# A change to a kernel

A Trainium2 kernel in raw Bass. Each change is traced through the code before it is run; then its result is given, and at the end why.

## The inputs

From the reference program:

~~~python
D_MODEL = 1024
BATCH = 1
SEQ = 256
DEPTH = 2
N_MIXERS = 2
N_HGRN_LAYERS = (DEPTH + 1) // 2
N_DSA_LAYERS = DEPTH // 2
HGRN_EXPAND = 128
HGRN_HEADS = D_MODEL // HGRN_EXPAND
HGRN_DK = HGRN_EXPAND
HGRN_DV = D_MODEL // HGRN_HEADS
HGRN_CHUNK = 32
ATT_HEADS = 16
ATT_HEAD_DIM = D_MODEL // ATT_HEADS
ATT_KV_HEADS = 2
ATT_GROUP = ATT_HEADS // ATT_KV_HEADS
IDX_HEADS = 8
IDX_HEAD_DIM = 64
TOPK_MAX = 256
Q_BLOCK = 128
DSA_SPLITS = (ATT_HEADS * ATT_HEAD_DIM, ATT_KV_HEADS * ATT_HEAD_DIM, ATT_KV_HEADS * ATT_HEAD_DIM,
              IDX_HEADS * IDX_HEAD_DIM, IDX_HEAD_DIM, IDX_HEADS)
DSA_IN_WIDTH = sum(DSA_SPLITS)
REL_BUCKETS = 32
REL_MAX_DIST = 128
D_FF = 2816
CONV_WIDTH = 3
EPS = 1e-6
NEG_BIG = -1e30
TINY = 1e-30
N_EVEN = (DEPTH + 1) // 2
N_ODD = DEPTH // 2
N_NORMS = 6
D_FF_2 = ((8 * D_MODEL // 3 + 127) // 128) * 128
FFN_RES = 0.5
SB_HEADS = 8
SB_HEAD_DIM = 64
SB_WIDTH = SB_HEADS * SB_HEAD_DIM
SB_BLOCK = 128
CONV_CH = D_MODEL // 2
def setup_inputs(seed=0):
    out = dict(first_inputs(seed))
    for name, value in second_inputs(seed + 1).items():
        if name != "x":
            out[name + "_2"] = value
    return out
def setup_inputs(seed=0):
    import zlib
    import numpy as np
    out = dict(_drawn_inputs(seed))
    spreads = {}
    factors = {'gla_b_gate_2': 8.0}
    for name, (base, spread) in spreads.items():
        noise = np.random.default_rng([zlib.crc32(name.encode()), seed]).standard_normal(out[name].shape)
        drawn = base * np.exp(spread * noise) if base else spread * noise
        out[name] = __import__('jax').numpy.asarray(drawn.astype(out[name].dtype))
    for name, factor in factors.items():
        out[name] = (out[name] * factor).astype(out[name].dtype)
    return out
~~~

## The kernel

This version passes the check below. Parts that the changes do not touch are left out, as marked.

~~~python
from contextlib import ExitStack
import math
import numpy as np
import concourse.bass as bass
from concourse import mybir
F32 = mybir.dt.float32
F32R = mybir.dt.float32r
BF16 = mybir.dt.bfloat16
U8 = mybir.dt.uint8
ALU = mybir.AluOpType
ACT = mybir.ActivationFunctionType
AX_X = mybir.AxisListType.X
P = 128
D = 1024
SEQ = 256
NTB = SEQ // P
NK = D // P
FF = 2816
SLAB = 256
NF = FF // SLAB
RING = 4
EPS = 1e-6
NEG_BIG = -1e30
TAKEN = -3e38
# ... lines 25 to 28 left out
ATT_HEADS = 16
IDX_HEADS = 8
# ... lines 31 to 38 left out
DISTS = 3 * P
IDENT, CAUSAL, STRICT, TRI, ONES, ONEHOT, ZEROS = 0, 128, 256, 384, 512, 640, 1024
CONST_COLS = ZEROS + 512
# ... lines 42 to 44 left out
    row, col = i[:, None], i[None, :]
# ... lines 46 to 59 left out
        same = row // (2 * m) == col // (2 * m)
# ... lines 61 to 65 left out
    def __call__(self, sem, more=1):
# ... lines 67 to 72 left out
    def take(self, slot, dmas=1):
# ... lines 74 to 80 left out
def build(nc, A, out):
    with ExitStack() as ctx:
        def sb(name, shape, dt=F32):
            return ctx.enter_context(nc.sbuf_tensor(name, shape, dt))
        def sem(name):
            return ctx.enter_context(nc.semaphore(name))
# ... lines 87 to 90 left out
        x_hi = sb("x_hi", [P, NK, SEQ], F32R)
        x_lo = sb("x_lo", [P, NK, SEQ], F32R)
        xn = sb("xn", [P, NTB, D])
        g_hi = sb("g_hi", [P, 2, SEQ], F32R)
        g_lo = sb("g_lo", [P, 2, SEQ], F32R)
        const = sb("const", [P, CONST_COLS])
        level_mask = sb("level_mask", [P, len(LEVELS), P], U8)
        cols = sb("cols", [P, 640])
        small = sb("small", [P, 160])
        arena = sb("arena", [P, 16384])
        ps = ctx.enter_context(nc.psum_tensor("ps", [P, 8, 512], F32))
        bias_dram = nc.dram_tensor("bias_rows", (ATT_HEADS, P, DISTS), F32, kind="Internal").ap()
        ident = const[:, IDENT:IDENT + P]
# ... lines 104 to 106 left out
        std = small[:, 4:6]
        rstd = small[:, 6:8]
        head_ssq = small[:, 8:24]
        head_ms = small[:, 24:40]
        head_std = small[:, 40:56]
        head_rstd = small[:, 56:72]
        lb = small[:, 72:80]
        one_minus_lb = small[:, 80:88]
# ... lines 115 to 124 stand in the diff
        ln_rstd = small[:, 146:148]
        def words(a, n):
            return arena[:, a:a + n]
        proj = words(0, 16 * 512).rearrange("p (s n) -> p s n", n=512)
        ff_c = words(0, 1024).rearrange("p (b g t) -> p b g t", b=2, g=2)
        ff_s = words(1024, 512).rearrange("p (b t) -> p b t", b=2)
        ff_g = words(1536, 512).rearrange("p (b t) -> p b t", b=2)
        gain_row = words(15360, 1024)
        bias_x = words(8192, 16 * 256).rearrange("p (h c) -> p h c", h=ATT_HEADS)
# ... lines 134 to 160 left out
        bias_vec = words(15488, DISTS)
# ... lines 162 to 173 left out
        bias_vec_done, bias_vec_copied, bias_out, bias_in = (
            sem("bias_vec_done"), sem("bias_vec_copied"), sem("bias_out"), sem("bias_in"))
# ... lines 176 to 178 left out
        xn_ready, turned, x_hi_done, x_ready = sem("xn_ready"), sem("turned"), sem("x_hi_done"), sem("x_ready")
        proj_free = [sem(f"proj_free{s}") for s in range(RING)]
# ... lines 181 to 190 left out
        act_step = sem("act_step")
        la_gate, la_ln_in, la_ln, la_k = sem("la_gate"), sem("la_ln_in"), sem("la_ln"), sem("la_k")
        la_diff, la_exp, la_factors, la_scores = sem("la_diff"), sem("la_exp"), sem("la_factors"), sem("la_scores")
        la_masked, la_cross = sem("la_masked"), sem("la_cross")
        la_out, la_sq, la_ms, la_std, la_silu = sem("la_out"), sem("la_sq"), sem("la_ms"), sem("la_std"), sem("la_silu")
# ... lines 196 to 204 stand in the diff
            sem("cv_sig"), sem("cv_pad"), sem("cv_tap"), sem("cv_turn"), sem("cv_ms"), sem("cv_std"), sem("cv_norm"),
            sem("cv_back"), sem("cv_silu"))
        stored = sem("stored")
        block = ctx.enter_context(nc.Block())
        def col_slab(w, c0, n=SLAB):
            return w[:, bass.ds(c0, n)].rearrange("(c p) n -> p c n", p=P)
        def row_slab(w, r0):
            return w[bass.ds(r0, SLAB), :].rearrange("(c p) n -> p c n", p=P)
        def raw_cols(s, a=0, n=SLAB):
            return raw[s][:, :].rearrange("p (c n) -> p c n", c=NK)[:, :, a:a + n]
# ... lines 215 to 221 left out
        dsa_in, dsa_out = A["dsa_w_in"][0], A["dsa_w_out"][0]
        hyb_in, hyb_out = A["hyb_w_in_2"][0], A["hyb_w_out_2"][0]
        gla_in, gla_out = A["gla_w_in_2"][0], A["gla_w_out_2"][0]
        DSA_K, DSA_V, DSA_QI, DSA_KI, DSA_W = 1024, 1152, 1280, 1792, 1856
# ... lines 226 to 231 left out
        def gla_views():
            return dict(
                q=words(0, 1024), k=words(1024, 1024), v=proj[:, 4:8, :], gate=words(4096, 2048),
                x=words(6656, 1024), f=words(6656, 1024), b=words(8704, 1024), e=words(9728, 1024),
                qt=words(10752, 1024), kt=xn[:, 0, :], scores=words(12800, 1024), cross=words(13824, 512),
                sq=[words(6656, 1024), words(7680, 1024)], rank=proj[0:GATE_RANK, 12, 0:SEQ])
        def dsa_views():
            return dict(
# ... lines 240 to 246 stand in the diff
        def hyb_views():
            return dict(
                q=words(0, 1024).rearrange("p (c t) -> p c t", t=SEQ), k_all=words(1024, 1024),
                k=words(1024, 1024).rearrange("p (c t) -> p c t", t=SEQ),
                u=words(2048, 1024).rearrange("p (c t) -> p c t", t=SEQ), gate=words(3072, 1024),
                v=proj[:, 8:10, :], pad=words(5120, 4 * (SEQ + CONV_TAPS - 1)).rearrange("p (c t) -> p c t", c=4),
                co=words(6400, 1024).rearrange("p (c t) -> p c t", t=SEQ), cs=words(7424, 1024).rearrange("p (c t) -> p c t", t=SEQ),
# ... lines 254 to 262 left out
        def _(sp):
            ring = Uses()
            def load(slot, pieces):
                u, _ = ring.take(slot, len(pieces))
                sp.wait_ge(slab_ready[slot], u + 1)
                for dst, src in pieces:
                    sp.dma_start(dst, src).then_inc(raw_full[slot], 16)
            def load_four_columns(w, c0, n, stride=RING * SLAB):
                with sp.Fori(0, n) as i:
                    for s in range(RING):
                        sp.wait_ge(slab_ready[s], i + (ring.uses[s] + 1))
                        sp.dma_start(raw_cols(s), col_slab(w, i * stride + (c0 + s * SLAB))).then_inc(raw_full[s], 16)
# ... lines 275 to 279 left out
            def load_ffn(f):
# ... lines 281 to 283 left out
                with sp.Fori(0, NF - 1) as i:
                    sp.wait_ge(slab_ready[0], i + (ring.uses[0] + 1))
                    sp.dma_start(raw_cols(0), col_slab(up, i * SLAB + SLAB)).then_inc(raw_full[0], 16)
                    sp.wait_ge(slab_ready[1], i + (ring.uses[1] + 1))
                    sp.dma_start(raw_cols(1), col_slab(up, i * SLAB + (FF + SLAB))).then_inc(raw_full[1], 16)
                    sp.wait_ge(slab_ready[2], i + (ring.uses[2] + 1))
                    sp.dma_start(raw_rows(2), row_slab(down, i * SLAB)).then_inc(raw_full[2], 16)
                for s in range(3):
                    ring.skip(s, NF - 1)
                load(3, [(raw_rows(3), row_slab(down, (NF - 1) * SLAB))])
# ... lines 294 to 308 stand in the diff
            load_four_columns(hyb_in, 0, 2, stride=6 * SLAB)
            for s in range(2):
                load(s, [(raw_cols(s), col_slab(hyb_in, 4 * SLAB + s * SLAB))])
            load_out(hyb_out)
            load_ffn(3)
            load_ffn(4)
            load(2, [(raw_cols(2, 0, GATE_RANK), col_slab(gla_in, 12 * SLAB, GATE_RANK))])
# ... lines 316 to 322 left out
        def _(pool):
            ring = Uses()
            def low(slot, u):
                pool.wait_ge(hi_done[slot], u + 1)
                pool.tensor_tensor(w_lo[slot][:, :], raw[slot][:, :], w_hi[slot][:, :].bitcast(F32), ALU.subtract)\
                    .then_inc(slab_ready[slot], 1)
            def low_one(slot):
                u, _ = ring.take(slot)
                low(slot, u)
            def low_four(n):
                with pool.Fori(0, n) as i:
                    for s in range(RING):
                        low(s, i + ring.uses[s])
                for s in range(RING):
                    ring.skip(s, n)
# ... lines 338 to 346 left out
            low_four(3)
            pool.wait_ge(la_gate, 1)
            for hd in range(HG_HEADS):
                k = hgrn_views()["k"][:, hd * SEQ:hd * SEQ + SEQ]
                ins = pool.tensor_scalar(k, k, one_minus_lb[:, hd:hd + 1], None, ALU.mult)
            ins.then_inc(la_k, 1)
            low_four(2)
# ... lines 354 to 360 stand in the diff
            low_one(0)
            low_one(1)
            low_four(1)
            low_ffn()
            low_ffn()
            low_one(2)
            low_four(4)
            low_ffn()
        @block.scalar
        def _(act):
            ring, want = Uses(), Tally()
            consts = 0
            products_done = 4
            made = [0] * RING
            def fetch(dst, src):
                nonlocal consts
                act.dma_start(dst, src).then_inc(const_in, 16)
                consts += 16
            def link(ins):
                ins.then_inc(act_step, 1)
                act.wait_ge(act_step, want(act_step))
            def high(slot, u, full):
                act.wait_ge(raw_full[slot], full)
                act.wait_ge(slab_used[slot], u + 1)
                act.activation(w_hi[slot][:, :], raw[slot][:, :], ACT.Copy).then_inc(hi_done[slot], 1)
            def high_one(slot, dmas=1):
                high(slot, *ring.take(slot, dmas))
            def high_four(n):
                with act.Fori(0, n) as i:
                    for s in range(RING):
                        high(s, i + ring.uses[s], i * 16 + (ring.dmas[s] + 16))
                for s in range(RING):
                    ring.skip(s, n)
# ... lines 394 to 402 stand in the diff
                for tb in range(NTB):
                    ready(tb)
                    act.activation(xn[:, tb, :], src(tb), ACT.Square, accum_out=ssq[:, tb:tb + 1]).then_inc(rms_sq, 1)
                    act.wait_ge(rms_ms, want(rms_ms))
                    act.activation(std[:, tb:tb + 1], ms[:, tb:tb + 1], ACT.Sqrt).then_inc(rms_std, 1)
            def rms_residual(updates):
                rms(lambda tb: h[:, tb, :], lambda tb: act.wait_ge(h_ready, 2 * updates - 1 + tb) if updates else None)
            def split_turned(gains):
                for c in range(NK):
                    if c % 2 == 0:
                        act.wait_ge(turned, want(turned))
                    act.activation(x_hi[:, c, :], ps[:, 4 + c // 2, c % 2 * SEQ:c % 2 * SEQ + SEQ], ACT.Copy,
                                   scale=gains[c]).then_inc(x_hi_done, 1)
# ... lines 416 to 427 left out
            def ffn(conv, f_conv, f):
# ... lines 429 to 436 left out
                def start_gate(b, i):
                    up_done(b, i)
                    bank = ps[:, 4 + b, :]
                    if conv:
                        for g in range(2):
                            c = i * 2 + (row_of["ffn_conv_w"] + f_conv * 132 + 88 + g * 22 + b)
                            cb = i * 2 + (row_of["ffn_conv_b"] + f_conv * 44 + g * 22 + b)
                            ins = act.activation(ff_c[:, b, g, :], bank[:, g * SEQ:g * SEQ + SEQ], ACT.Identity,
                                                 bias=cols[:, bass.ds(cb, 1)], scale=cols[:, bass.ds(c, 1)])
                        ins.then_inc(conv_in[b], 1)
                    else:
                        act.activation(ff_s[:, b, :], bank[:, 0:SEQ], ACT.Silu).then_inc(silu_done[b], 1)
# ... lines 449 to 451 left out
                def split(b, i):
# ... lines 453 to 455 left out
                    act.activation(g_hi[:, b, :], ff_g[:, b, :], ACT.Copy).then_inc(gt_hi[b], 1)
# ... lines 457 to 484 left out
            high_one(0)
            act.wait_ge(const_in, consts)
            act.wait_ge(rows_turned, 1)
            act.activation(cols[:, 0:n_rows], ps[:, 0:2, :].rearrange("p b n -> p (b n)")[:, 0:n_rows], ACT.Copy).then_inc(cols_ready, 1)
# ... lines 489 to 495 stand in the diff
            for s in range(1, RING):
                high_one(s)
            def linear_attention(H, slabs):
                for n, m in enumerate(LEVELS + [P]):
                    for half in halves(la["e"], m):
                        act.wait_ge(la_diff, want(la_diff))
                        act.activation(half, half, ACT.Exp).then_inc(la_exp, 1)
# ... lines 503 to 508 left out
                for tb in range(NTB):
                    act.wait_ge(la_out, want(la_out))
                    act.activation(la["sq"][tb], ps[:, 2 * tb:2 * tb + 2, :].rearrange("p b n -> p (b n)"), ACT.Square)\
                        .then_inc(la_sq, 1)
                    act.wait_ge(la_ms, want(la_ms))
                    at = tb * H
                    act.activation(head_std[:, at:at + H], head_ms[:, at:at + H], ACT.Sqrt).then_inc(la_std, 1)
# ... lines 516 to 522 left out
            for s in range(RING):
                evacuate(s, proj[:, 8 + s, :])
                high_one(s)
                if s == 0:
                    act.wait_ge(la_ln_in, 1)
                    act.activation(la["f"], la["f"], ACT.Ln)
                    act.activation(la["ln2"], la["ln2"], ACT.Ln, scale=1.0 / LN_EDGE).then_inc(la_ln, 1)
            linear_attention(HG_HEADS, {min(2 * s + 2, 7): [(s, proj[:, 12 + s, :])] for s in range(RING)})
            split_turned([col("hgrn_gate_norm")] * NK)
            high_one(0)
            high_one(1)
            norm("ffn_norm", 0, 1)
            ffn(True, 0, 0)
            act.wait_ge(bias_out, 16)
# ... lines 537 to 570 stand in the diff
                if n >= 2:
                    act.wait_ge(at_pv, n - 1)
                act.activation(dsa["pt"][:, n % 2, 0:S], ps[:, 2 + n % 2, 0:S], ACT.Copy).then_inc(at_pt, 1)
            for n in range(UNITS + 2):
                if n < UNITS:
# ... lines 576 to 585 stand in the diff
            ffn(True, 1, 1)
            def fetch_gain(src):
                act.dma_start(gain_row, src.unsqueeze(0).broadcast_to([P, D])).then_inc(gain_in, 16)
            def pre(l, g, updates):
                norm("norm_g_2", l * 6 + g, updates)
            high_one(0)
            high_one(1)
# ... lines 593 to 595 left out
            for l in range(2):
# ... lines 597 to 611 left out
                if l == 0:
# ... lines 613 to 623 left out
                    def stick_exp(hd):
# ... lines 625 to 629 left out
                        act.activation(hyb["l"][:, hd % 2, :], hyb["l"][:, hd % 2, :], ACT.Ln, bias=1.0).then_inc(sb_ln, 1)
                    def stick_weights(hd):
# ... lines 632 to 634 left out
                        act.activation(hyb["w"][:, hd % 2, :], ps[:, hd % 4, 0:3 * P], ACT.Exp).then_inc(sb_w, 1)
# ... lines 636 to 641 left out
                    for b in range(2):
                        act.activation(x_hi[:, 2 * b:2 * b + 2, :].rearrange("p c t -> p (c t)"), ps[:, 4 + b, :], ACT.Copy)\
                            .then_inc(x_hi_done, 1)
                    act.wait_ge(cv_ms, 1)
                    act.activation(ln_std, ln_mv.rearrange("p (b s) -> p b s", s=2)[:, :, 1], ACT.Sqrt).then_inc(cv_std, 1)
                    for c in range(4):
                        act.wait_ge(cv_back, c // 2 + 1)
                        act.activation(hyb["cs"][:, c, :], ps[:, 2 + c // 2, c % 2 * SEQ:c % 2 * SEQ + SEQ], ACT.Silu,
                                       bias=col("conv_ln_b_2", c), scale=col("conv_ln_g_2", c)).then_inc(cv_silu, 1)
# ... lines 651 to 685 left out
        def _(dve):
            used, made, want = [0] * RING, [0] * RING, Tally()
# ... lines 688 to 690 left out
            def link(ins):
                ins.then_inc(dve_step, 1)
                dve.wait_ge(dve_step, want(dve_step))
            def flat(bank, n=1):
                return ps[:, bank:bank + n, :].rearrange("p b n -> p (b n)")
            def copy_product(s, at, parts=(P, 512), scale=1.0):
                used[s] += 1
                made[s] += 1
                dve.wait_ge(slab_used[s], used[s] + 1)
                dst, src = arena[0:parts[0], at:at + parts[1]], ps[0:parts[0], 4 + s, 0:parts[1]]
                dve.tensor_scalar(dst, src, scale, None, ALU.mult).then_inc(proj_free[s], 1)
            def copy_products(n, at):
                for j in range(n):
                    copy_product(j % RING, at + j * 512)
# ... lines 705 to 721 left out
            def split_turned(gains):
                for c in range(NK):
                    if c % 2 == 0:
                        dve.wait_ge(x_hi_done, want(x_hi_done, 2))
                    dve.scalar_tensor_tensor(x_lo[:, c, :], ps[:, 4 + c // 2, c % 2 * SEQ:c % 2 * SEQ + SEQ], gains[c],
                                             x_hi[:, c, :].bitcast(F32), ALU.mult, ALU.subtract).then_inc(x_ready, 1)
# ... lines 728 to 751 left out
            def ffn(conv, f_conv, f):
                q0 = f * NF
                def body(i, last):
                    if conv:
                        for b in range(2):
                            bank = ps[:, 4 + b, :]
                            def tap(g, k):
                                shift = 2 - k
                                c = i * 2 + (row_of["ffn_conv_w"] + f_conv * 132 + k * 44 + g * 22 + b)
                                dst = ff_c[:, b, g, shift:SEQ]
# ... lines 762 to 790 left out
            def linear_attention(la, H, dv, gains):
                q, k, qt, kt, b, e = la["q"], la["k"], la["qt"], la["kt"], la["b"], la["e"]
                scores = la["scores"]
                banks = H // 2
# ... lines 795 to 811 left out
                for n in range(banks):
                    dve.wait_ge(la_scores, want(la_scores))
                    ins = dve.tensor_tensor(by_head(scores, n), by_head(flat(n), 0),
                                            ident.unsqueeze(1).broadcast_to([P, 4, P]), ALU.mult)
                ins.then_inc(la_masked, 1)
                for n, m in enumerate(levels):
# ... lines 818 to 821 left out
                    if n + 1 < len(levels):
                        differences(n + 1)
                        mask = level_mask[:, n, :].rearrange("p (n two m) -> p n two m", two=2, m=m)[:, :, 1, :]
                        mask = mask.unsqueeze(1).broadcast_to([P, 8, P // (2 * m), m])
                        dve.wait_ge(la_masked, want(la_masked))
                        for bank in range(H // 4):
                            dve.wait_ge(la_scores, want(la_scores))
                            at = scores[:, bank * 1024:bank * 1024 + 1024]\
# ... lines 830 to 834 left out
                dve.wait_ge(la_factors, want(la_factors, 2))
                dve.wait_ge(la_scores, want(la_scores, H // 4))
                dve.tensor_copy(la["cross"][:, 0:H * P], flat(2, H // 4)).then_inc(la_cross, 1)
                gate = la["gate"].rearrange("p (s n) -> p s n", n=512)
                for tb in range(NTB):
                    a, z = tb * H, tb * H + H
                    dve.wait_ge(la_sq, want(la_sq))
                    link(dve.tensor_reduce(head_ssq[:, a:z], la["sq"][tb].rearrange("p (h d) -> p h d", d=dv), AX_X, ALU.add))
                    dve.tensor_scalar(head_ms[:, a:z], head_ssq[:, a:z], 1.0 / dv, EPS, ALU.mult, ALU.add).then_inc(la_ms, 1)
                    dve.wait_ge(la_std, want(la_std))
                    link(dve.reciprocal(head_rstd[:, a:z], head_std[:, a:z]))
                    if tb == 0:
                        dve.wait_ge(la_silu, want(la_silu))
                    for hd in range(H):
                        c = hd * dv
                        ins = dve.scalar_tensor_tensor(
                            xn[:, tb, c:c + dv], ps[:, 2 * tb + c // 512, c % 512:c % 512 + dv], head_rstd[:, a + hd:a + hd + 1],
                            gate[:, c // SLAB, tb * SLAB + c % SLAB:tb * SLAB + c % SLAB + dv], ALU.mult, ALU.mult)
                    ins.then_inc(xn_ready, 1)
                split_turned(gains)
            def low_of_banks(n):
                for b in range(n):
                    dve.wait_ge(x_hi_done, want(x_hi_done))
                    dve.tensor_tensor(x_lo[:, 2 * b:2 * b + 2, :].rearrange("p c t -> p (c t)"), ps[:, 4 + b, :],
                                      x_hi[:, 2 * b:2 * b + 2, :].bitcast(F32).rearrange("p c t -> p (c t)"), ALU.subtract)\
                        .then_inc(x_ready, 1)
            for s in range(RING):
                dve.sem_inc(slab_ready[s], 1)
                dve.sem_inc(slab_used[s], 1)
                dve.sem_inc(proj_free[s], 1)
# ... lines 865 to 869 left out
            dve.tensor_tensor(lb_a, lb_col, lb_col, ALU.subtract).then_inc(lb_step, 1)
# ... lines 871 to 889 left out
            dve.tensor_tensor(la["f"], la["f"], la["ln2"], ALU.add).then_inc(la_q, 1)
            dve.wait_ge(la_q, 1)
            dve.wait_ge(bias_out, 16)
            linear_attention(la, HG_HEADS, P, [col("hgrn_gate_norm")] * NK)
            out_used()
            add_product()
            norm("ffn_norm", 0)
            ffn(True, 0, 0)
# ... lines 898 to 923 stand in the diff
                    link(dve.max(top8, src))
# ... lines 925 to 956 stand in the diff
            ffn(True, 1, 1)
            add_product()
            dve.wait_ge(gain_in, want(gain_in, 16))
            for tb in range(NTB):
                r = inverse_rms(tb)
                dve.scalar_tensor_tensor(h[:, tb, :], h[:, tb, :], r, gain_row, ALU.mult, ALU.mult)\
                    .then_inc(h_ready, 1)
            for l in range(2):
# ... lines 965 to 968 left out
                if l == 0:
# ... lines 970 to 974 left out
                    dve.tensor_scalar(hyb["k_all"], hyb["k_all"], 64 ** -0.5, None, ALU.mult).then_inc(sb_k, 1)
# ... lines 976 to 980 left out
                    def convolve(n):
                        for _ in range(n):
# ... lines 983 to 985 left out
                            src, dst, w = hyb["pad"][:, c, k:k + SEQ], hyb["co"][:, c, :], col("conv_dw_w_2", k * 4 + c)
                            if k == 0:
                                dve.tensor_scalar(dst, src, w, col("conv_dw_b_2", c), ALU.mult, ALU.add).then_inc(cv_tap, 1)
                            else:
                                dve.wait_ge(cv_tap, want(cv_tap))
                                dve.scalar_tensor_tensor(dst, src, w, dst, ALU.mult, ALU.add).then_inc(cv_tap, 1)
                    def stick_softplus(hd):
# ... lines 993 to 995 left out
                        dve.scalar_tensor_tensor(hyb["sp"][:, hd % 2, :], ps[:, hd % 4, 0:3 * P], 0.0, hyb["l"][:, hd % 2, :],
                                                 ALU.max, ALU.add).then_inc(sb_sp, 1)
# ... lines 998 to 1011 left out
                    dve.tensor_scalar(var, var, EPS, None, ALU.add).then_inc(cv_ms, 1)
                    dve.wait_ge(cv_std, 1)
                    link(dve.reciprocal(ln_rstd, ln_std))
                    for tb in range(NTB):
                        dve.tensor_scalar(xn[:, tb, 0:512], ps[:, 6 + tb, :], ln_mv[:, 2 * tb:2 * tb + 1], ln_rstd[:, tb:tb + 1],
                                          ALU.subtract, ALU.mult).then_inc(cv_norm, 1)
                    for c in range(4):
                        dve.wait_ge(x_hi_done, want(x_hi_done))
# ... lines 1020 to 1045 left out
        def _(pe):
            used, made, want = [0] * RING, [0] * RING, Tally()
# ... lines 1048 to 1056 left out
            def features(s, bank, a, n, at, fresh=None):
                for k in range(NK):
                    if fresh is not None:
                        pe.wait_ge(x_ready, fresh + max(k + 1, 2 * (bank - 4) + 2))
                    ins = three(ps[0:n, bank, at:at + SEQ], weights(s, k * SLAB + a, n), acts(k), k == 0, k == NK - 1)
                return ins
            def tokens(s, bank, a, n, at, blocks=range(NTB)):
                for tb in blocks:
                    for k in range(NK):
                        ins = three(ps[:, bank, at + tb * n:at + tb * n + n], acts(k, tb * P, P), weights(s, k * SLAB + a, n),
                                    k == 0, k == NK - 1)
                return ins
            def feature_slab(s, fresh=None):
# ... lines 1070 to 1073 left out
            def project_four(how, n, fresh=None):
                with pe.Fori(0, n) as i:
                    for s in range(RING):
                        pe.wait_ge(slab_ready[s], i + (used[s] + 2))
                        pe.wait_ge(proj_free[s], i + (made[s] + 1))
                        (how(s) if s or fresh is None else how(s, fresh)).then_inc(slab_used[s], 1)
                for s in range(RING):
                    used[s] += n
                    made[s] += n
# ... lines 1083 to 1087 left out
            def project(how, s):
                begin(s)
                how(s).then_inc(slab_used[s], 1)
# ... lines 1091 to 1099 left out
            def x_new():
                return want(x_ready, NK) - NK
            def x_split(n=NK):
                pe.wait_ge(x_ready, want(x_ready, n))
            def turn():
                for tb in range(NTB):
                    pe.wait_ge(xn_ready, want(xn_ready))
                    for c in range(NK):
                        at = c % 2 * SEQ + tb * P
                        ins = pe.transpose(ps[:, 4 + c // 2, at:at + P], xn[:, tb, c * P:c * P + P], ident)
                        if tb == NTB - 1 and c % 2 == 1:
                            ins.then_inc(turned, 1)
            def project_out(fresh=None):
                for s in range(RING):
                    pe.wait_ge(slab_ready[s], used[s] + 2)
                    for tb in range(NTB):
                        for kk in range(2):
                            k = 2 * s + kk
                            if fresh is not None and tb == 0:
                                pe.wait_ge(x_ready, fresh + k + 1)
                            for half in range(2):
                                ins = three(ps[:, 2 * tb + half, :], acts(k, tb * P, P), weights(s, kk * D + half * 512, 512),
                                            k == 0, k == NK - 1)
                        if s == RING - 1 and tb == 0:
                            ins.then_inc(half_done, 1)
                    ins.then_inc(slab_used[s], 1)
                    used[s] += 1
            def ffn(f):
# ... lines 1128 to 1131 left out
                def up(i, ahead):
                    pe.wait_ge(slab_ready[0], i + (used[0] + 2 + ahead))
                    fresh = None if ahead else x_new()
# ... lines 1135 to 1161 left out
            def linear_attention(la, H, dv, between):
# ... lines 1163 to 1172 left out
                for n, m in enumerate(LEVELS):
                    between(n)
                    pe.wait_ge(la_factors, want(la_factors, 2))
# ... lines 1176 to 1179 left out
                def outputs(tb):
                    for hd in range(H):
# ... lines 1182 to 1184 left out
                        ins = pe.matmul(o, la["scores"][:, n * P:n * P + P], v_of(la, tb, hd, dv), start=True, stop=tb == 0,
                                        skip_group_check=True)
                        if tb == 1:
                            ins = pe.matmul(o, la["cross"][:, hd * P:hd * P + P], v_of(la, 0, hd, dv), start=False, stop=True,
                                            skip_group_check=True)
                    ins.then_inc(la_out, 1)
                pe.wait_ge(la_masked, want(la_masked, 1 + len(LEVELS)))
                all_copied()
                outputs(0)
                pe.wait_ge(la_factors, want(la_factors, 2))
# ... lines 1195 to 1197 left out
                pe.wait_ge(la_cross, want(la_cross))
# ... lines 1199 to 1209 left out
            project_four(token_slab, 1)
            la = hgrn_views()
            pe.wait_ge(la_q, 1)
            pe.wait_ge(la_k, 1)
            linear_attention(la, HG_HEADS, P, lambda n: half_token_slab(n // 2, n % 2))
            turn()
            project_out(x_new())
# ... lines 1217 to 1245 stand in the diff
                a = hd % 2 * 64
# ... lines 1247 to 1259 stand in the diff
                    ins = pe.transpose(ps[:, 2 + n % 2, sb_ * P:sb_ * P + P], dsa["a"][:, n % 4, sb_ * P:sb_ * P + P], ident)
                ins.then_inc(at_tr, 1)
# ... lines 1262 to 1272 stand in the diff
                if n < UNITS:
                    queries_keys(n)
                if 2 <= n < UNITS + 2:
# ... lines 1276 to 1283 stand in the diff
                turn()
                ffn(2 + 2 * l)
                turn()
                if l == 0:
                    hyb = hyb_views()
                    project_four(feature_slab, 2, x_new())
                    project(token_slab, 0)
                    project(token_slab, 1)
                    pe.wait_ge(sb_k, 1)
                    def stick_logits(hd):
                        a, c = hd % 2 * 64, hd // 2
                        q, k = hyb["q"][a:a + 64, c, :], hyb["k"][a:a + 64, c, :]
                        bank = ps[:, hd % 4, :]
# ... lines 1297 to 1300 left out
                        for c0 in (0, SEQ):
                            ins = pe.matmul(bank[:, c0:c0 + P], ident, const[:, STRICT:STRICT + P], start=False, stop=False,
                                            skip_group_check=True)
                        ins.then_inc(sb_z, 1)
                    def stick_rest(hd):
                        pe.wait_ge(sb_sp, hd + 1)
                        bank, sp_ = ps[:, hd % 4, :], hyb["sp"][:, hd % 2, :]
# ... lines 1308 to 1334 left out
                    pe.wait_ge(cv_norm, NTB)
                    for c in range(4):
                        for tb in range(NTB):
                            at = c % 2 * SEQ + tb * P
# ... lines 1339 to 1342 left out
                else:
                    la = gla_views()
                    pe.wait_ge(slab_ready[2], used[2] + 2)
# ... lines 1346 to 1363 left out
                    fresh = x_new()
# ... lines 1365 to 1372 left out
def kernel(**inputs):
# ... lines 1374 to 1380 left out
    A = {name: nc.dram_tensor("in_" + name, a.shape, mybir.dt.from_np(a.dtype), kind="ExternalInput").ap()
# ... lines 1382 to 1386 left out
~~~

## The check

Each version is built for the chip and then run in the instruction-level simulator with its race detector on. The run must end, and the outputs must be finite and agree with the reference within bounds. A version can fail by a data race, a semaphore race, a deadlock, NaN or inf, wrong values, a read of memory that it has not written, or a refusal by the build. The simulator fills memory that was never written with NaN and refuses most reads of bytes that still belong to an earlier tile. The race detector takes semaphore waits and drains, with what follows from them, as order. Queue order serves between TensorE's matmuls and transposes, except in the row-tile case below; on another engine it does not order a compute instruction's write after an earlier compute instruction's read, whatever the distance. It also counts as data races, when nothing orders them, two engines on one PSUM bank and 32-partition quadrant, reads included; two matmuls from different row tiles of one tiling mode into one bank and quadrant; and two Pool instructions in which different Q7 cores both read or both write the same 16 partitions, the cores being counted from each operand's start partition. A wait on an engine's compute instruction covers its earlier compute instructions. Most reads of SBUF or PSUM bytes last written under another tensor's name are refused, padding included.

## Change 1, to the kernel above

~~~diff
--- before.py
+++ after.py
@@ -115,10 +115,6 @@
         lb_a = small[:, 88:96]
         lb_b = small[:, 96:104]
         top8 = small[:, 104:112]
-        att_max = small[:, 112:116]
-        att_neg = small[:, 116:120]
-        att_sum = small[:, 120:124]
-        att_inv = small[:, 124:128]
         ln_stats = small[:, 128:140]
         ln_mv = small[:, 140:144]
         ln_std = small[:, 144:146]
@@ -196,9 +192,8 @@
         la_q = sem("la_q")
         gate_rank, gate_mm, gate_x, gate_ln = sem("gate_rank"), sem("gate_mm"), sem("gate_x"), sem("gate_ln")
         ix_dots, ix_relu, ix_acc = sem("ix_dots"), sem("ix_relu"), sem("ix_acc")
-        at_k, at_qk, at_max, at_exp, at_p, at_tr, at_pt, at_pv = (
-            sem("at_k"), sem("at_qk"), sem("at_max"), sem("at_exp"), sem("at_p"), sem("at_tr"), sem("at_pt"), sem("at_pv"))
-        at_bank = sem("at_bank")
+        at_mask, at_bias, at_qk, at_max, at_exp, at_tr, at_pt, at_pv = (
+            sem("at_mask"), sem("at_bias"), sem("at_qk"), sem("at_max"), sem("at_exp"), sem("at_tr"), sem("at_pt"), sem("at_pv"))
         sb_k, sb_z, sb_ln, sb_sp, sb_rest, sb_w, sb_pv = (
             sem("sb_k"), sem("sb_z"), sem("sb_ln"), sem("sb_sp"), sem("sb_rest"), sem("sb_w"), sem("sb_pv"))
         cv_sig, cv_pad, cv_tap, cv_turn, cv_ms, cv_std, cv_norm, cv_back, cv_silu = (
@@ -240,7 +235,9 @@
                 q=words(0, 2048).rearrange("p (c t) -> p c t", t=SEQ), k=words(2048, 512).rearrange("p (c t) -> p c t", t=SEQ),
                 qi=words(2560, 1024).rearrange("p (c t) -> p c t", t=SEQ), ki=words(3584, SEQ),
                 v=words(3584 + SEQ, SEQ).rearrange("p (b n) -> p b n", b=NTB), w=words(4096, 16),
-                w_scaled=words(4112, 16), relu=words(4608, 512).rearrange("p (b s) -> p b s", b=2),
+                w_scaled=words(4112, 16), att_min=words(4128, 32), att_sum=words(4160, 32), att_inv=words(4192, 32),
+                relu=words(12288, 6 * 512).rearrange("p (b s) -> p b s", b=6),
+                bias_0=words(12288, ATT_HEADS * P).rearrange("p (h c) -> p h c", h=ATT_HEADS),
                 score=words(5120, 512).rearrange("p (b s) -> p b s", b=2), rest=words(5632, SEQ),
                 mask=words(6144, 512).rearrange("p (b s) -> p b s", b=2),
                 a=words(6656, 1024).rearrange("p (b s) -> p b s", b=4), pt=words(7680, 512).rearrange("p (b s) -> p b s", b=2))
@@ -294,15 +291,15 @@
             load_four_columns(hgrn_in, 0, 4)
             load_out(hgrn_out)
             load_ffn(0)
+            ki = dsa_in[:, DSA_KI:DSA_KI + 64].rearrange("(c p) n -> p c n", p=P)
+            load(0, [(raw_cols(0, 0, 64), ki), (raw_cols(0, 64, 64), ki), (raw_cols(0, P, P), col_slab(dsa_in, DSA_V, P))])
+            load(1, [(raw_cols(1), col_slab(dsa_in, DSA_QI))])
+            load(2, [(raw_cols(2), col_slab(dsa_in, DSA_QI + SLAB))])
+            load(3, [(raw_cols(3, 0, IDX_HEADS), col_slab(dsa_in, DSA_W, IDX_HEADS))])
             for s in range(RING):
                 load(s, [(raw_cols(s), col_slab(dsa_in, s * SLAB))])
             k0, k1 = (dsa_in[:, DSA_K + 64 * j:DSA_K + 64 * j + 64].rearrange("(c p) n -> p c n", p=P) for j in range(2))
-            ki = dsa_in[:, DSA_KI:DSA_KI + 64].rearrange("(c p) n -> p c n", p=P)
             load(0, [(raw_cols(0, 64 * j, 64), k) for j, k in enumerate([k0, k0, k1, k1])])
-            load(1, [(raw_cols(1), col_slab(dsa_in, DSA_QI))])
-            load(2, [(raw_cols(2), col_slab(dsa_in, DSA_QI + SLAB))])
-            load(3, [(raw_cols(3, 0, 64), ki), (raw_cols(3, 64, 64), ki), (raw_cols(3, P, P), col_slab(dsa_in, DSA_V, P))])
-            load(0, [(raw_cols(0, 0, IDX_HEADS), col_slab(dsa_in, DSA_W, IDX_HEADS))])
             load_out(dsa_out)
             load_ffn(1)
             load_ffn(2)
@@ -354,7 +351,19 @@
             low_ffn()
             low_four(2)
             low_one(0)
-            low_four(1)
+            pool.wait_ge(bias_in, 16)
+            dsa = dsa_views()
+            for tb in range(NTB):
+                pool.wait_ge(at_mask, tb + 1)
+                if tb:
+                    pool.wait_ge(at_bias, 4)
+                for g in range(0, ATT_HEADS, 4):
+                    S = (tb + 1) * P
+                    dst = bias_x[:, g:g + 4, :] if tb else dsa["bias_0"][:, g:g + 4, :]
+                    pool.tensor_tensor(dst, bias_x[:, g:g + 4, SEQ - S:SEQ],
+                                       dsa["mask"][:, tb, 0:S].unsqueeze(1).broadcast_to([P, 4, S]), ALU.add).then_inc(at_bias, 1)
+            for s in (1, 2, 3, 0):
+                low_one(s)
             low_ffn()
             low_ffn()
             low_four(2)
@@ -394,9 +403,9 @@
             def all_copied():
                 for s in range(RING):
                     act.wait_ge(proj_free[s], made[s] + 1)
-            def evacuate(s, dst):
+            def evacuate(s, dst, scale=1.0):
                 act.wait_ge(slab_used[s], ring.uses[s] + 1)
-                act.activation(dst, ps[:, 4 + s, :], ACT.Copy).then_inc(proj_free[s], 1)
+                act.activation(dst, ps[:, 4 + s, :], ACT.Copy, scale=scale).then_inc(proj_free[s], 1)
                 made[s] += 1
             def rms(src, ready):
                 act.activation(small[:, 152:153], const[:, ZEROS:ZEROS + 1], ACT.Sqrt)
@@ -489,7 +498,7 @@
             act.wait_ge(lb_step, 1)
             act.activation(lb_b, lb_a, ACT.Exp).then_inc(lb_step, 1)
             act.wait_ge(bias_vec_done, 1)
-            link(act.activation(bias_vec[0:ATT_HEADS, :], ps[0:ATT_HEADS, 2, 0:DISTS], ACT.Copy))
+            link(act.activation(bias_vec[0:ATT_HEADS, :], ps[0:ATT_HEADS, 2, 0:DISTS], ACT.Copy, scale=-1.0))
             act.dma_start(bias_dram, bias_vec[0:ATT_HEADS, :].unsqueeze(1).broadcast_to([ATT_HEADS, P, DISTS]))\
                 .then_inc(bias_out, 16)
             norm("attn_norm", 0, 0)
@@ -537,34 +546,35 @@
             act.wait_ge(h_ready, 2 * 1)
             act.dma_start(bias_x[:, :, :], bass.AP(bias_dram.tensor, P - 1, [[DISTS - 1, P], [P * DISTS, ATT_HEADS], [1, SEQ]]))\
                 .then_inc(bias_in, 16)
-            high_one(0)
+            high_one(0, 3)
             high_one(1)
             norm("attn_norm", 1, 2)
             high_one(2)
             high_one(3)
+            for s in range(RING):
+                made[s] += 1
+            high_four(1)
+            dsa = dsa_views()
+            def index_relu(bank):
+                act.wait_ge(ix_dots, bank + 1)
+                act.activation(dsa["relu"][:, bank, :], ps[:, bank % 4, :], ACT.Relu).then_inc(ix_relu, 1)
+            q_words = words(0, 2048).rearrange("p (s n) -> p s n", s=RING)
+            evacuate(0, q_words[:, 0, :])
             high_one(0, 4)
-            high_one(1)
-            high_one(2)
-            high_one(3, 3)
-            high_one(0)
-            high_four(1)
-            for j in range(9):
-                made[j % RING] += 1
-            dsa = dsa_views()
-            for tb in range(NTB):
-                S = (tb + 1) * P
-                for hd in range(IDX_HEADS):
-                    n = tb * IDX_HEADS + hd
-                    act.wait_ge(ix_dots, n + 1)
-                    if n >= 2:
-                        act.wait_ge(ix_acc, n - 1)
-                    act.activation(dsa["relu"][:, n % 2, 0:S], ps[:, n % 4, 0:S], ACT.Relu).then_inc(ix_relu, 1)
+            for bank in range(4):
+                index_relu(bank)
+            evacuate(1, q_words[:, 1, :])
+            for bank in range(4, 6):
+                index_relu(bank)
+            for s in range(2, RING):
+                evacuate(s, q_words[:, s, :])
+            evacuate(0, words(2048, 512), -64 ** -0.5)
             UNITS = NTB * ATT_HEADS
             def exps(n):
                 S = (n // ATT_HEADS + 1) * P
                 act.wait_ge(at_max, n + 1)
-                act.activation(dsa["a"][:, n % 4, 0:S], dsa["a"][:, n % 4, 0:S], ACT.Exp, bias=att_neg[:, n % 4:n % 4 + 1],
-                               accum_out=att_sum[:, n % 4:n % 4 + 1]).then_inc(at_exp, 1)
+                act.activation(dsa["a"][:, n % 4, 0:S], dsa["a"][:, n % 4, 0:S], ACT.Exp, scale=-1.0,
+                               bias=dsa["att_min"][:, n:n + 1], accum_out=dsa["att_sum"][:, n:n + 1]).then_inc(at_exp, 1)
             def copy_turned(n):
                 S = (n // ATT_HEADS + 1) * P
                 act.wait_ge(at_tr, n + 1)
@@ -576,10 +586,9 @@
                     exps(n)
                 if n >= 2:
                     copy_turned(n - 2)
-            act.wait_ge(at_pv, UNITS)
-            for b in range(4):
-                act.activation(x_hi[:, 2 * b:2 * b + 2, :].rearrange("p c t -> p (c t)"), ps[:, 4 + b, :], ACT.Copy)\
-                    .then_inc(x_hi_done, 1)
+                if n in (6, 10, 14, 18):
+                    high_one((n // 4) % 4)
+            split_turned([1.0] * NK)
             high_one(0)
             high_one(1)
             norm("ffn_norm", 1, 3)
@@ -898,26 +907,33 @@
             add_product()
             norm("attn_norm", 1)
             dsa = dsa_views()
-            copy_products(8, 0)
-            copy_product(0, 4096, (P, 2 * IDX_HEADS))
+            copy_product(0, 3584)
+            copy_product(1, 2560)
+            copy_product(2, 3072)
+            copy_product(3, 4096, (P, 2 * IDX_HEADS))
             all_copied()
-            dve.tensor_scalar(words(2048, 512), words(2048, 512), 64 ** -0.5, None, ALU.mult).then_inc(at_k, 1)
+            for s in (0, 1, 2, 3, 0):
+                used[s] += 1
+                made[s] += 1
             link(dve.tensor_scalar(dsa["w_scaled"], dsa["w"], IDX_HEADS ** -0.5 * 64 ** -0.5, None, ALU.mult))
             for tb in range(NTB):
                 S = (tb + 1) * P
                 score = dsa["score"][:, tb, 0:S]
-                diag = dsa["score"][:, tb, S - P:S]
                 for hd in range(IDX_HEADS):
-                    n = tb * IDX_HEADS + hd
                     w = dsa["w_scaled"][:, tb * IDX_HEADS + hd:tb * IDX_HEADS + hd + 1]
-                    dve.wait_ge(ix_relu, n + 1)
-                    r = dsa["relu"][:, n % 2, 0:S]
+                    bank, at = (2 * (1 + hd // 4) + hd % 2, hd // 2 % 2) if tb else (hd % 2, hd // 2)
+                    dve.wait_ge(ix_relu, bank + 1)
+                    r = dsa["relu"][:, bank, at * S:at * S + S]
                     if hd == 0:
                         dve.tensor_scalar(score, r, w, None, ALU.mult).then_inc(ix_acc, 1)
                     else:
-                        dve.wait_ge(ix_acc, n)
+                        dve.wait_ge(ix_acc, tb * IDX_HEADS + hd)
                         dve.scalar_tensor_tensor(score, r, w, score, ALU.mult, ALU.add).then_inc(ix_acc, 1)
-                dve.wait_ge(ix_acc, n + 1)
+            dve.wait_ge(ix_acc, NTB * IDX_HEADS)
+            for tb in range(NTB):
+                S = (tb + 1) * P
+                score = dsa["score"][:, tb, 0:S]
+                diag = dsa["score"][:, tb, S - P:S]
                 link(dve.tensor_tensor(diag, diag, const[:, CAUSAL:CAUSAL + P], ALU.add))
                 rest, src = dsa["rest"][:, 0:S], score
                 for _ in range(TOP_K // 8):
@@ -925,32 +941,36 @@
                     link(dve.match_replace(rest, top8, src, TAKEN))
                     src = rest
                 mask = dsa["mask"][:, tb, 0:S]
-                link(dve.tensor_scalar(mask, rest, TAKEN, NEG_BIG, ALU.is_gt, ALU.mult))
+                link(dve.tensor_scalar(mask, rest, TAKEN, -NEG_BIG, ALU.is_gt, ALU.mult))
                 diag = dsa["mask"][:, tb, S - P:S]
-                link(dve.tensor_tensor(diag, diag, const[:, CAUSAL:CAUSAL + P], ALU.add))
+                dve.tensor_tensor(diag, diag, const[:, CAUSAL:CAUSAL + P], ALU.subtract).then_inc(at_mask, 1)
             UNITS = NTB * ATT_HEADS
             def logits(n):
-                S = (n // ATT_HEADS + 1) * P
+                tb, hd = divmod(n, ATT_HEADS)
+                S = (tb + 1) * P
                 slot = n % 4
+                dve.wait_ge(at_bias, 4 * tb + hd // 4 + 1)
                 dve.wait_ge(at_qk, n + 1)
                 if n >= 4:
                     dve.wait_ge(at_tr, n - 3)
-                link(dve.tensor_tensor_reduce(dsa["a"][:, slot, 0:S], ps[:, n % 2, 0:S], dsa["mask"][:, n // ATT_HEADS, 0:S],
-                                              1.0, -3.0e38, ALU.add, ALU.max, att_max[:, slot:slot + 1]))
-                dve.tensor_scalar(att_neg[:, slot:slot + 1], att_max[:, slot:slot + 1], -1.0, None, ALU.mult).then_inc(at_max, 1)
-            def normalise(n):
-                S = (n // ATT_HEADS + 1) * P
-                slot = n % 4
-                dve.wait_ge(at_exp, n + 1)
-                link(dve.reciprocal(att_inv[:, slot:slot + 1], att_sum[:, slot:slot + 1]))
-                a = dsa["a"][:, slot, 0:S]
-                dve.tensor_scalar(a, a, att_inv[:, slot:slot + 1], None, ALU.mult).then_inc(at_p, 1)
-            for n in range(UNITS + 1):
-                if n < UNITS:
-                    logits(n)
-                if n >= 1:
-                    normalise(n - 1)
-            low_of_banks(4)
+                bias = bias_x[:, hd, :] if tb else dsa["bias_0"][:, hd, :]
+                dve.tensor_tensor_reduce(dsa["a"][:, slot, 0:S], ps[:, n % 2, 0:S], bias, 1.0, 3.0e38, ALU.add, ALU.min,
+                                         dsa["att_min"][:, n:n + 1]).then_inc(at_max, 1)
+            def normalise(tb):
+                a, z = tb * ATT_HEADS, (tb + 1) * ATT_HEADS
+                dve.wait_ge(at_exp, z)
+                link(dve.reciprocal(dsa["att_inv"][:, a:z], dsa["att_sum"][:, a:z]))
+                dve.wait_ge(at_pv, z)
+                dve.tensor_tensor(xn[:, tb, :].rearrange("p (h d) -> p h d", d=64),
+                                  flat(4 + 2 * tb, 2).rearrange("p (h d) -> p h d", d=64),
+                                  dsa["att_inv"][:, a:z].unsqueeze(2).broadcast_to([P, ATT_HEADS, 64]), ALU.mult)\
+                    .then_inc(xn_ready, 1)
+            for n in range(UNITS):
+                logits(n)
+                if n == ATT_HEADS + 5:
+                    normalise(0)
+            normalise(1)
+            split_turned([1.0] * NK)
             out_used()
             add_product()
             norm("ffn_norm", 1)
@@ -1217,29 +1237,42 @@
             turn()
             ffn(0)
             turn()
-            project_four(feature_slab, 1, x_new())
-            for s in range(3):
+            fresh = x_new()
+            def index_keys_and_values(s):
+                features(s, 4 + s, 0, P, 0, fresh)
+                return tokens(s, 4 + s, P, P, SEQ)
+            project(index_keys_and_values, 0)
+            for s in range(1, 3):
                 project(feature_slab, s)
-            def index_keys_and_values(s):
-                features(s, 4 + s, 0, P, 0)
-                return tokens(s, 4 + s, P, P, SEQ)
-            project(index_keys_and_values, 3)
-            project(lambda s: tokens(s, 4 + s, 0, IDX_HEADS, 0), 0)
+            project(lambda s: tokens(s, 4 + s, 0, IDX_HEADS, 0), 3)
             dsa = dsa_views()
+            def index_dots(pair):
+                tb = min(pair, 1)
+                S = (tb + 1) * P
+                per = 512 // S
+                if pair == 2:
+                    pe.wait_ge(ix_relu, 2)
+                for i in range(per):
+                    for odd in range(2):
+                        hd = (max(pair - 1, 0) * per + i) * 2 + odd
+                        ins = pe.matmul(ps[:, 2 * pair % 4 + odd, i * S:i * S + S],
+                                        dsa["qi"][odd * 64:odd * 64 + 64, hd // 2, tb * P:tb * P + P],
+                                        dsa["ki"][odd * 64:odd * 64 + 64, 0:S], start=True, stop=True, skip_group_check=True)
+                        if i == per - 1:
+                            ins.then_inc(ix_dots, 1)
+            copied = list(made)
+            project(feature_slab, 0)
+            for s in range(RING):
+                pe.wait_ge(proj_free[s], copied[s] + 1)
+            index_dots(0)
+            index_dots(1)
+            project(feature_slab, 1)
+            index_dots(2)
+            for s in (2, 3, 0):
+                project(feature_slab, s)
             all_copied()
-            for tb in range(NTB):
-                S = (tb + 1) * P
-                for hd in range(IDX_HEADS):
-                    n = tb * IDX_HEADS + hd
-                    a = hd % 2 * 64
-                    if n >= 4:
-                        pe.wait_ge(ix_relu, n - 3)
-                    pe.matmul(ps[:, n % 4, 0:S], dsa["qi"][a:a + 64, hd // 2, tb * P:tb * P + P], dsa["ki"][a:a + 64, 0:S],
-                              start=True, stop=True).then_inc(ix_dots, 1)
+            pe.wait_ge(ix_relu, 6)
             UNITS = NTB * ATT_HEADS
-            pe.wait_ge(at_k, 1)
-            pe.wait_ge(bias_in, 16)
-            pe.wait_ge(ix_relu, NTB * IDX_HEADS)
             def queries_keys(n):
                 tb, hd = divmod(n, ATT_HEADS)
                 S = (tb + 1) * P
@@ -1247,13 +1280,11 @@
                 if n >= 2:
                     pe.wait_ge(at_max, n - 1)
                 pe.matmul(ps[:, n % 2, 0:S], dsa["q"][a:a + 64, hd // 2, tb * P:tb * P + P],
-                          dsa["k"][a:a + 64, hd // (ATT_HEADS // 2), 0:S], start=True, stop=False, skip_group_check=True)
-                c = (1 - tb) * P
-                pe.matmul(ps[:, n % 2, 0:S], ident, bias_x[:, hd, c:c + S], start=False, stop=True, skip_group_check=True)\
+                          dsa["k"][a:a + 64, hd // (ATT_HEADS // 2), 0:S], start=True, stop=True, skip_group_check=True)\
                     .then_inc(at_qk, 1)
             def turn_probs(n):
                 tb = n // ATT_HEADS
-                pe.wait_ge(at_p, n + 1)
+                pe.wait_ge(at_exp, n + 1)
                 if n >= 2:
                     pe.wait_ge(at_pt, n - 1)
                 for sb_ in range(tb + 1):
@@ -1262,11 +1293,10 @@
             def values(n):
                 tb, hd = divmod(n, ATT_HEADS)
                 pe.wait_ge(at_pt, n + 1)
-                a, c = hd % 2 * 64, hd // 2
                 kv = hd // (ATT_HEADS // 2) * 64
-                o = ps[a:a + 64, 4 + c // 2, c % 2 * SEQ + tb * P:c % 2 * SEQ + tb * P + P]
+                o = ps[:, 4 + 2 * tb + hd // 8, hd % 8 * 64:hd % 8 * 64 + 64]
                 for sb_ in range(tb + 1):
-                    ins = pe.matmul(o, dsa["v"][:, sb_, kv:kv + 64], dsa["pt"][:, n % 2, sb_ * P:sb_ * P + P],
+                    ins = pe.matmul(o, dsa["pt"][:, n % 2, sb_ * P:sb_ * P + P], dsa["v"][:, sb_, kv:kv + 64],
                                     start=sb_ == 0, stop=sb_ == tb, skip_group_check=True)
                 ins.then_inc(at_pv, 1)
             for n in range(UNITS + 3):
@@ -1276,8 +1306,9 @@
                     turn_probs(n - 2)
                 if n >= 3:
                     values(n - 3)
-            x_split(4)
-            project_out()
+            pe.wait_ge(xn_ready, want(xn_ready, 0) + NTB)
+            turn()
+            project_out(x_new())
             turn()
             ffn(1)
             for l in range(2):
~~~

### Trace

1. Hunks in order.
 - `att_max`, `att_neg`, `att_sum`, `att_inv` leave `small`. Semaphores `at_k`, `at_p`, `at_bank` go; `at_mask`, `at_bias` come.
 - `dsa_views`: `att_*` at words 4128 to 4224, `relu` becomes six slots at 12288 to 15360, `bias_0` at 12288 to 14336.
 - SP: the slab with ki and V comes first in slot 0 (3 DMAs), then qi, qi, w, then q0 to q3, then k in slot 0 (4 DMAs).
 - Pool: adds the mask to the bias, then lows in order 1, 2, 3, 0.
 - ACT: `evacuate` takes a scale, `bias_vec` is negated, and six whole-bank relus, five evacuations, a negated exp and interleaved `high_one` follow.
 - DVE: four copies, new relu indices, positive mask, min-reduce, per-block `normalise` into `xn`.
 - PE: paired index dots, no bias matmul, values with tokens on partitions, then `turn` and `project_out(x_new())`.

2. Slab order. SP fills slots 0,1,2,3 | 0,1,2,3 | 0 and then the `dsa_out` slabs. ACT runs `high_one(0, 3)`, 1, 2, 3, `high_four(1)`, `high_one(0, 4)`, and then n = 6, 10, 14, 18 give `(n // 4) % 4` = 1, 2, 3, 0. Pool runs `low_four(2)`, `low_one(0)`, then 1, 2, 3, 0. The counts are per slot, so the changed slot order is harmless. DMA counts 3 and 4 match the lists of pieces.

3. Products. Each engine used to account for nine. PE projects 0,1,2,3,0,1,2,3,0. DVE copies four and adds five to `used` and `made`. ACT adds four to `made` and evacuates five. `proj_free[0]` goes up by DVE, then ACT twice, and each PE `begin` waits between them, so those increments are ordered. Landing places: 3584 receives ki (256 words) and v (256 words); 2560 and 3072 receive qi; 4096 to 4112 receives w. `w_scaled` ends at 4128, where `att_min` starts. No overlap appears.

4. Do the first features overwrite turned data in bank 4? `pe.wait_ge(x_ready, fresh + max(k + 1, 2 * (bank - 4) + 2))` requires fresh+2 at k=0, when ACT and DVE have both read c=0 and 1. By k=7 all eight chunks are split, so banks 5 to 7 are free too.

5. Index dots. Pair 0: S=128, per=4, banks 0 and 1, heads 0 to 7; DVE reads `hd % 2, hd // 2`, the same places. Pair 1: S=256, banks 2 and 3, heads 0 to 3; DVE reads slots 2+hd%2, positions 0 and 1. Pair 2: banks 0 and 1 again, heads 4 to 7; DVE reads slots 4 and 5, position `hd // 2 % 2`, so heads 4 and 6 give 0 and 1. Every bank is filled to 512 columns before the whole-bank relu. Two row tiles are in play, but `odd` selects both tile and bank, so no bank sees both tiles. Reuse of banks 0 and 1 is guarded by `pe.wait_ge(ix_relu, 2)`. The qi and ki reads follow the four `copied[s] + 1` waits.

6. Could this weave deadlock? ACT needs q0 projected, then dots 0 to 3; PE gives them before slab 1. PE's pair 2 needs relus 0 and 1, which come ahead of `evacuate(1)`. The k slab's `begin` needs `evacuate(0, q_words...)`, which ACT issues first. No cycle.

7. DVE scores. Waits `tb * IDX_HEADS + hd` are 1 to 7, then 9 to 15; the wait for 16 precedes the top-k. `rest` is reused for block 1, but its last block 0 reader (the mask op) is linked. The causal subtraction carries `at_mask`, which also covers the linked ops before it.

8. Pool bias. Does `bias_0` overwrite relu data still being read? `at_mask` 1 follows DVE's wait for all 16 accumulations, so no. Block 0 reads `bias_x[:, g:g+4, 128:256]`, matching the removed c=128. Block 1 updates `bias_x` in place. Pool queue order would not protect the earlier reads, but `if tb: pool.wait_ge(at_bias, 4)` does. Operands are SBUF float32 on all partitions from 0, so each Q7 core keeps its own partitions. The DMA source of `bias_x` is covered by `bias_in` 16. DVE waits 1 to 4 for block 0 and 5 to 8 for block 1.

9. Signs. k carries -1/8, `bias_vec` carries -1, mask is +1e30, and the causal constant is subtracted. So a = -(logit), the min is minus the maximum, and `ACT.Exp, scale=-1.0, bias=att_min` gives exp(logit - max). The min seed 3.0e38 exceeds 2e30. The reduce has one PSUM input and one SBUF input, within the Trainium skill's VectorE limit of one PSUM tensor input (PSUM — Partial Sum Buffer).

10. Unit loop. Qk goes to bank n%2 behind `at_max` n-1; head parity equals n%2, so each bank keeps one row tile. First use follows `ix_relu` 6. Slot n%4 is rewritten behind `at_tr` n-3. `turn_probs` waits `at_exp` n+1. `att_min` and `att_sum` have 32 columns, one per unit, with no reuse. q and k reads follow `all_copied()`.

11. Values. Unit 0 writes bank 4 columns 0 to 64; unit 15 writes bank 5 columns 448 to 512; unit 16 starts at bank 6; unit 31 ends in bank 7. Each group finishes before the next starts in its bank. A start clears bits, not data, as the Trainium skill states on PSUM, so earlier heads survive. The product is pt.T @ v = [token, 64].

12. Does `normalise(0)` after `logits(21)` stall? It needs `at_exp` 16 and `at_pv` 16. PE's `values(15)` comes at trip 18, needing `at_pt` 16 from ACT trip 17, which needs `at_max` 18; DVE has already given 22. `logits(21)` needs `at_tr` 18, reached at PE trip 19, also fed by logits already issued. Block 1 writes banks 6 and 7 while DVE reads 4 and 5, so no bank conflict. The tail `normalise(1)` needs only work already fed.

13. ACT's `high_one` inside the loop waits for its own slab's load and on old slabs: slots 1, 2, 3 were released by q projections and slot 0 by k. SP loads slot 0's `dsa_out` after the k low, which Pool does before its mask wait. No cycle.

14. Turning. Transposes for block 0 write banks 4 to 7, while `normalise(1)` reads 6 and 7. `pe.wait_ge(xn_ready, want(xn_ready, 0) + NTB)` demands both blocks first, closing it. `xn` was last read by transposes whose `turned` count reached DVE through `x_hi_done`. ACT posts eight `x_hi_done`, DVE takes 2 four times and posts eight `x_ready`, and `x_new()` takes NK. Banks 0 to 3 for the output are past DVE's reads through `xn_ready` and ACT's through `at_pt`. Head-major columns of `xn` keep the former feature order.

15. Left-out lines hide the bodies of `Uses`, `Tally` and other arena views; no printed line conflicts with them. Every printed suspicion closed. The riskiest new access is Pool's in-place `bias_x` update after its own reads, closed by `pool.wait_ge(at_bias, 4)`; next is the transpose into banks 6 and 7, closed by the combined `xn_ready` wait. The forecast is that the version passes.

Verdict before the run: it passes the check (chance of passing: 87 in 100).

### Result

The version passed the check.

## Why change 1 passed

A near version failed with a data race:

~~~text
PsumBankConflict: PSUM bank conflict (core 0): PE WRITE(ps) and the earlier PE WRITE(ps) both use PSUM bank 0, partitions 0-31, and nothing orders them: the earlier instruction is PE instruction #2683 and engine PE is only synchronized with PE instructions through #2634. PSUM collision: two Tensor Engine matmuls from different row tiles (stationary operands at SBUF partitions 0 and 64, tiling mode 64x128) write the same PSUM bank quadrant (partitions 0-127 and 0-127) without ordering. The PE array runs different row tiles of one tiling mode concurrently; on trn2 this is NRT error 1004 (PSUM_COLLISION) at 4 or more fp32 columns per matmul and silently wrong sums at 1-2 columns.
[cut]
~~~

From that version to this one:

~~~diff
--- before.py
+++ after.py
@@ -920,10 +920,9 @@
                 S = (tb + 1) * P
                 score = dsa["score"][:, tb, 0:S]
-                per = 512 // S
                 for hd in range(IDX_HEADS):
                     w = dsa["w_scaled"][:, tb * IDX_HEADS + hd:tb * IDX_HEADS + hd + 1]
-                    bank = 2 * tb + hd // per
+                    bank, at = (2 * (1 + hd // 4) + hd % 2, hd // 2 % 2) if tb else (hd % 2, hd // 2)
                     dve.wait_ge(ix_relu, bank + 1)
-                    r = dsa["relu"][:, bank, hd % per * S:hd % per * S + S]
+                    r = dsa["relu"][:, bank, at * S:at * S + S]
                     if hd == 0:
                         dve.tensor_scalar(score, r, w, None, ALU.mult).then_inc(ix_acc, 1)
@@ -1248,24 +1247,26 @@
             project(lambda s: tokens(s, 4 + s, 0, IDX_HEADS, 0), 3)
             dsa = dsa_views()
-            def index_dots(banks):
-                for j in banks:
-                    tb = 0 if j < 2 else 1
-                    S = (tb + 1) * P
-                    per = 512 // S
-                    if j >= 4:
-                        pe.wait_ge(ix_relu, j - 3)
-                    for i in range(per):
-                        hd = (j - 2 * tb) * per + i
-                        a = hd % 2 * 64
-                        ins = pe.matmul(ps[:, j % 4, i * S:i * S + S], dsa["qi"][a:a + 64, hd // 2, tb * P:tb * P + P],
-                                        dsa["ki"][a:a + 64, 0:S], start=True, stop=True, skip_group_check=True)
-                    ins.then_inc(ix_dots, 1)
+            def index_dots(pair):
+                tb = min(pair, 1)
+                S = (tb + 1) * P
+                per = 512 // S
+                if pair == 2:
+                    pe.wait_ge(ix_relu, 2)
+                for i in range(per):
+                    for odd in range(2):
+                        hd = (max(pair - 1, 0) * per + i) * 2 + odd
+                        ins = pe.matmul(ps[:, 2 * pair % 4 + odd, i * S:i * S + S],
+                                        dsa["qi"][odd * 64:odd * 64 + 64, hd // 2, tb * P:tb * P + P],
+                                        dsa["ki"][odd * 64:odd * 64 + 64, 0:S], start=True, stop=True, skip_group_check=True)
+                        if i == per - 1:
+                            ins.then_inc(ix_dots, 1)
             copied = list(made)
             project(feature_slab, 0)
             for s in range(RING):
                 pe.wait_ge(proj_free[s], copied[s] + 1)
-            index_dots(range(4))
+            index_dots(0)
+            index_dots(1)
             project(feature_slab, 1)
-            index_dots(range(4, 6))
+            index_dots(2)
             for s in (2, 3, 0):
                 project(feature_slab, s)
~~~

The riskiest place is the set of index dots. Their operands alternate between partitions 0 and 64, so they form two row tiles, and several heads now share a bank. `ps[:, 2 * pair % 4 + odd, i * S:i * S + S]` takes both bank and row tile from `odd`. Pair 0 puts heads 0, 2, 4, 6 in bank 0 and heads 1, 3, 5, 7 in bank 1; pair 1 uses banks 2 and 3; pair 2 returns to banks 0 and 1 with the same tiles. DVE follows through `2 * (1 + hd // 4) + hd % 2` and `hd % 2`.

The near version had `a = hd % 2 * 64` but wrote `ps[:, j % 4, ...]` with `hd = (j - 2 * tb) * per + i`. For j = 0, bank 0 received heads 0 to 3 from partitions 0, 64, 0, 64, with no wait between them. Its message names exactly bank 0, partitions 0 and 64, mode 64x128. The pair is likely heads 0 and 1; the message does not name them.

The deciding rule is in the message, in the check's text and in the Trainium skill's PSUM page: different row tiles of one tiling mode must not write one bank and quadrant unordered. TensorE queue order is not enough there. The message and the skill page agree that the chip raises error 1004.

The trace in hindsight. The forecast was right. Step 5 decided it: it saw that "`odd` selects both tile and bank, so no bank sees both tiles", and the near version shows what happens otherwise. Step 10 carries the same rule on to the query-key products, where head parity equals n%2. Step 15 calls Pool's in-place `bias_x` update the riskiest access; the `at_bias` wait does close it, and no run shows that update without its wait (not run). Step 15 leaves the bodies of `Uses`, `Tally` and other arena views open; the pass settles for the checker that they hide no fault. The sign argument in step 9 and the deadlock arguments in steps 6, 12 and 13 are consistent with the pass.

To carry over. When matmuls whose operands start at different partition halves are packed several to a PSUM bank, list the row tile and bank of each, and check that unordered writes of one tiling mode into one bank and quadrant all come from one row tile. Then check that the reader's indices follow the new placement.
